# A change to a kernel

A Trainium2 kernel in raw Bass. Each change is traced through the code before it is run; then its result is given, and at the end why.

## The inputs

From the reference program:

~~~python
D_MODEL = 1024
BATCH = 1
SEQ = 1024
DEPTH = 1
D_MIX = D_MODEL
D_A = D_MIX // 2
D_B = D_MIX - D_A
HEAD_DIM = 64
N_GROUPS_A = D_A // HEAD_DIM
N_GROUPS_B = D_B // HEAD_DIM
K_SHORT = 3
K_CONFORMER = 31
K_FFN = 3
D_FF = 2816
D_IN = 3 * D_A + 2 * D_B
RMS_EPS = 1e-6
LN_EPS = 1e-5
DEPTH_2 = 2
N_A = DEPTH_2 // 2
N_B = DEPTH_2 - N_A
EXPAND = 2
A_WIDTH = EXPAND * D_MODEL
POOL_WINDOWS = (2, 4, 8, 16)
N_POOL_GROUPS = len(POOL_WINDOWS)
GROUP_WIDTH = A_WIDTH // N_POOL_GROUPS
N_HEADS = D_MODEL // HEAD_DIM
N_KV_HEADS = max(1, N_HEADS // 8)
GQA_GROUPS = N_HEADS // N_KV_HEADS
B_WIDTH = N_HEADS * HEAD_DIM
WINDOW = 128
BLOCK = 128
N_BUCKETS = 32
MAX_DISTANCE = 128
EPS = 1e-6
NEG_INF = -1e30
_drawn_inputs = setup_inputs
def setup_inputs(seed=0):
    out = dict(first_inputs(seed))
    for name, value in second_inputs(seed + 1).items():
        if name != "x":
            out[name + "_2"] = value
    return out
def setup_inputs(seed=0):
    import zlib
    import numpy as np
    out = dict(_drawn_inputs(seed))
    spreads = {}
    factors = {'conv_b_b': 4.085,
     'ln_b_b': 7.492,
     'norm_g_2': 4.152,
     'ada_b_2': 3.799,
     'a_scale_2': 3.038,
     'kv_norm_g_2': 8.0,
     'kv_ada_b_2': 8.0,
     'b_sinks_2': 64.0,
     'rel_bias_2': 3.25}
    for name, (base, spread) in spreads.items():
        noise = np.random.default_rng([zlib.crc32(name.encode()), seed]).standard_normal(out[name].shape)
        drawn = base * np.exp(spread * noise) if base else spread * noise
        out[name] = __import__('jax').numpy.asarray(drawn.astype(out[name].dtype))
    for name, factor in factors.items():
        out[name] = (out[name] * factor).astype(out[name].dtype)
    return out
~~~

## The kernel

This version passes the check below. Parts that the changes do not touch are left out, as marked.

~~~python
import math
from contextlib import ExitStack
import concourse.bass as bass
from concourse import mybir
P = 128
D = 1024
S = 1024
HALF = S // 2
KT = D // P
DM = 512
MT = DM // P
DFF = 2816
# ... lines 13 to 16 left out
HEADS, HD = 16, 64
# ... lines 18 to 101 left out
def build(nc, x_in, vec_in, slab_in, ada_in, c_in, rel_in, sink_in, row_scratch, skew_scratch, out):
# ... lines 103 to 105 left out
    with root:
        def sb(scope, name, shape, dt=f32):
            return scope.enter_context(nc.sbuf_tensor(name, shape, dt))
        def sem(name):
            return root.enter_context(nc.semaphore(name))
# ... lines 111 to 128 left out
        HH = sb(root, "norm_hi", [P, KT, S], f32r)
        HL = sb(root, "norm_lo", [P, KT, S], f32r)
        WH = [sb(root, f"w_hi{n}", [P, 1024], f32r) for n in range(6)]
        WL = [sb(root, f"w_lo{n}", [P, 1024], f32r) for n in range(6)]
        RAW = [sb(root, f"w_raw{n}", [P, 1024]) for n in range(2)]
        with ExitStack() as s:
            MYH = [sb(s, f"mix_y_hi{n}", [P, 2, S], f32r) for n in range(2)]
            MYL = [sb(s, f"mix_y_lo{n}", [P, 2, S], f32r) for n in range(2)]
            UB = [sb(s, f"glu{n}", [P, 1056]) for n in range(5)]
            rel = sb(s, "rel", [HEADS, BUCKETS])
            by_distance = sb(s, "by_distance", [HEADS, RLEN])
        with ExitStack() as s:
            sb(s, "below_rstd", [P, 7, S])
            RS = sb(s, "mix_rstd", [P, S])
        with ExitStack() as s:
            FYH = sb(s, "ffn_y_hi", [P, 3, S], f32r)
            FYL = sb(s, "ffn_y_lo", [P, 3, S], f32r)
            ADA = sb(s, "ada_raw", [P, 6, 1024])
            c_act = sb(s, "c_act", [P, D])
            SUM_PLAIN = ADA[:, 5, :]
        with ExitStack() as s:
            PH = sb(s, "pooled_hi", [P, 4, S], f32r)
            PL = sb(s, "pooled_lo", [P, 4, S], f32r)
            SZ = sb(s, "pool_gate", [P, 2, S])
            GYH = sb(s, "pool_y_hi", [P, 2, S], f32r)
            GYL = sb(s, "pool_y_lo", [P, 2, S], f32r)
            T = [sb(s, f"temp{n}", [P, 1044]) for n in range(3)]
        with ExitStack() as s:
            Q = sb(s, "q_then_o", [P, KT, S])
            KD = [sb(s, f"keys{n}", [P, S]) for n in range(2)]
            with ExitStack() as s2:
                BIAS = sb(s2, "bias", [P, 8, 2 * BLOCK])
                PB = [sb(s2, f"probs{n}", [P, 4, 2 * BLOCK + 1]) for n in range(4)]
                ZR = [sb(s2, "gate_raw", [P, S]), KD[0]]
            AYH = sb(s, "att_y_hi", [P, 2, S], f32r)
            AYL = sb(s, "att_y_lo", [P, 2, S], f32r)
            AZ = sb(s, "att_gate", [P, 2, S])
        V = [w[:, :].rearrange("p (b c) -> p b c", b=NB) for w in (WH[0], WL[0])]
        PT = [w[:, :].rearrange("p (k h q) -> p k (h q)", k=2, h=4) for w in (WH[1], WL[1])]
        VT = ZR[0]
        QP = Q[:, :, :].rearrange("p (n b) c -> p n (b c)", b=2)
        psum = root.enter_context(nc.psum_tensor("psum", [P, 8, 512], f32))
        bank = [psum[:, n, :] for n in range(8)]
        ACC = psum[:, 6:8, :].rearrange("p a b -> p (a b)")
        vec_ready = sem("vec_ready")
        x_ready = [sem(f"x_ready{n}") for n in range(8)]
        rel_ready, sink_ready = sem("rel_ready"), sem("sink_ready")
        setup_done = sem("setup_done")
        distance_blank, distance_done, rows_out, skew_out = (
            sem(n) for n in ("distance_blank", "distance_done", "rows_out", "skew_out"))
        bias_ready = [sem(f"bias_ready{n}") for n in range(4)]
        raw_ready = [sem(f"raw_ready{n}") for n in range(2)]
        keys_ready = sem("keys_ready")
        w_hi_done, slab_ready = sem("w_hi_done"), sem("slab_ready")
        tiles = sem("tiles")
        act_read, dve_read = sem("act_read"), sem("dve_read")
        dve_step = sem("dve_step")
        plain_hi, plain_lo, first_scaled, first_gate = (
            sem(n) for n in ("plain_hi", "plain_lo", "first_scaled", "first_gate"))
        slab1_half_hi, slab1_half_low = sem("slab1_half_hi"), sem("slab1_half_low")
        rstd_kept, gate_scaled, value_scaled = sem("rstd_kept"), sem("gate_scaled"), sem("value_scaled")
        tap_made, tap_added = sem("tap_made"), sem("tap_added")
        square_done, sum_done, stat_done, root_done, rstd_done = (
            sem(n) for n in ("square_done", "sum_done", "stat_done", "root_done", "rstd_done"))
        table_loaded = sem("table_loaded")
        squared_gain, rooted_gain = sem("squared_gain"), sem("rooted_gain")
        spread_done, rstd_copied = sem("spread_done"), sem("rstd_copied")
        ln_pre, ln_spread = sem("ln_pre"), sem("ln_spread")
        norm_done, hi_done, lo_done = sem("norm_done"), sem("hi_done"), sem("lo_done")
        pool_shifted, pool_low = sem("pool_shifted"), sem("pool_low")
        stream_normed, pool_normed, stream_gained = sem("stream_normed"), sem("pool_normed"), sem("stream_gained")
        glu_done, conv_done = sem("glu_done"), sem("conv_done")
        prod_done, my_done, my_hi, my_lo = sem("prod_done"), sem("my_done"), sem("my_hi"), sem("my_lo")
        ln_sum, ln_centred, ln_square, ln_added, ln_var, ln_root, ln_rstd, ln_scaled, ln_silu = (
            sem(n) for n in ("ln_sum", "ln_centred", "ln_square", "ln_added", "ln_var", "ln_root", "ln_rstd",
                             "ln_scaled", "ln_silu"))
        f_conv, f_silu, f_mul, f_hi, f_lo = (sem(n) for n in ("f_conv", "f_silu", "f_mul", "f_hi", "f_lo"))
        c_loaded, c_ready, ada_loaded, ada_summed, ada_read = (
            sem(n) for n in ("c_loaded", "c_ready", "ada_loaded", "ada_summed", "ada_read"))
        gains_done = sem("gains_done")
        p_done, p_hi, p_lo, gy_hi, gy_lo = (sem(n) for n in ("p_done", "p_hi", "p_lo", "gy_hi", "gy_lo"))
        v_turned, v_hi, v_split, ident_zero, ident_done = (
            sem(n) for n in ("v_turned", "v_hi", "v_split", "ident_zero", "ident_done"))
        scored, top_done, exp_done, inv_done, normed, turned, turned_hi, turned_split, mixed, o_read = (
# ... lines 213 to 219 stand in the diff
        def body(t, half=None):
            return t[:, 16:16 + S] if half is None else t[:, 16 + HALF * half:16 + HALF * half + HALF]
        def v(name, n=0):
            return vec[:, VEC[name] + n:VEC[name] + n + 1]
        MIX, FFN, FIN1, POOL, KV, ATT, FIN2 = range(7)
        SUMS_BEFORE = {MIX: 0, FFN: 1, POOL: 2, FIN1: 3, KV: 4, FIN2: 5}
        STATS_BEFORE = {MIX: 0, FFN: 1, POOL: 2, FIN1: 3, KV: 4, FIN2: 5}
        APPLIED_BEFORE = {FFN: 0, FIN1: 16, POOL: 16, KV: 32, ATT: 48, FIN2: 64}
        def squares(n, m):
            if n == FIN1:
                return c_act[:, hs(m % 2)]
            return body(UB[4] if n == MIX else T[0], m % 2)
        def quarter(q):
            return slice(HALF + HALF // 2 * q, HALF + HALF // 2 * (q + 1))
        def quarter_square(i):
            return body(T[0])[:, 256 * (i % 4):256 * (i % 4) + 256]
        def quarter_sum(q):
            return body(T[2])[:, quarter(q)]
        def quarter_sums(q, e):
            return 14 * SUMS_BEFORE[FIN2] + 7 + 7 * q + max(e, 1)
        STAT_AT = {FFN: 12, POOL: 11, KV: 12}
        LN_ORDER = [(half, 2 * pair + e) for pair in range(MT // 2) for half in range(2) for e in range(2)]
        def first_chunk(u):
            return 1 if (u % 16) // 2 == 0 else 0
        def chunks(u, chunk=0):
            return sum(2 - first_chunk(w) for w in range(u)) + max(0, chunk - first_chunk(u))
        def sum_place(n, half):
            return SUM_PLAIN[:, hs(half)] if n == FIN1 else body(T[2], half)
        POOL_LOWS = [(FFN, m) for m in (9, 11, 13)] + [(POOL, m) for m in (9, 12, 15)]
        POOL_LOWS += [(KV, m) for m in (9, 12, 15)] + [(ATT, m) for m in (1, 4, 10, 13)]
        def pool_lows(n, m):
            return sum(APPLIED_BEFORE[o] + i <= APPLIED_BEFORE[n] + m for o, i in POOL_LOWS)
        def dve_lows(n, m):
            return APPLIED_BEFORE[n] + m + 1 - pool_lows(n, m)
        def piece(n, m):
            if (n, m) in POOL_LOWS:
                at = HALF * (pool_lows(n, m) % 2)
                if n in (KV, ATT):
                    return PB[3][:, :, :].rearrange("p a b -> p (a b)")[:, 4 + at:4 + at + HALF]
                return T[1][:, 16 + at:16 + at + HALF]
            return bank[6 + m % 2]
        def values(n, group):
            return bank[4 + n].rearrange("p (b c) -> p b c", b=4)[:, :, HD * group:HD * group + HD]
        def mixed_part(side, part):
            cols = slice(2 * BLOCK * side, 2 * BLOCK * side + 2 * BLOCK)
            return bank[2][HD * part:HD * part + HD, cols].rearrange("p (a b) -> p a b", a=2)
        def mixed_place(w, side):
            group, sub = divmod(w, 16)
            return QP[HD * side:HD * side + HD, 2 * group:2 * group + 2, BLOCK * sub:BLOCK * sub + BLOCK]
        def query_tile(tile, half=None):
            pair = QP[:, tile // 2, :].rearrange("p (s b q) -> p s b q", b=2, q=HD)
            return pair[:, :, tile % 2, :] if half is None else pair[:, 8 * half:8 * half + 8, tile % 2, :]
        def by_window(row):
            return row.rearrange("p (s q) -> p s q", q=HD)
        def hidden(u):
            return max(0, 2 - u % 16) * HD
        def window_at(u):
            return HD if u % 2 else 1
        def sink_at(u):
            return slice(2 * BLOCK, 2 * BLOCK + 1) if u % 2 else slice(hidden(u), hidden(u) + 1)
        def window(u):
            return slice(window_at(u) + hidden(u), window_at(u) + WINDOW)
        def window_and_sink(u):
            return slice(HD + hidden(u), 2 * BLOCK + 1) if u % 2 else slice(hidden(u), 1 + WINDOW)
        def stat_bank(n, half):
            return bank[(6 if n == FIN1 else 4) + half]
        def spreads(n, half):
            return 2 * STATS_BEFORE[n] + half + 1
        def gain(n, k):
            if n == FFN:
                return v("ffn_g", k)
            if n == FIN1:
                return v("fin1_g", k)
            if n == FIN2:
                return v("fin2_g", k)
            at = KT * {POOL: 0, KV: 1, ATT: 2}[n] + k
            return gains[:, at:at + 1]
        def shift(n, k):
            if n not in (POOL, KV, ATT):
# ... lines 299 to 343 left out
        def _(gp):
            gp.wait_ge(setup_done, 1)
            def split(g, at, place, refill):
# ... lines 347 to 349 left out
                nc.gpsimd.tensor_tensor(WH[place][:, :], RAW[at % 2][:, :], zero[:, :].to_broadcast([P, 1024]),
                                        ALU.add).then_inc(w_hi_done, 1)
# ... lines 352 to 362 left out
            def piece_low(n, m):
# ... lines 364 to 366 left out
                if shift(n, k) is not None:
                    nc.gpsimd.tensor_tensor(src, src, shift(n, k).to_broadcast([P, HALF]), ALU.add).then_inc(pool_shifted, 1)
# ... lines 369 to 371 left out
            def sums(n, free=None, first=0, last=16):
# ... lines 373 to 375 left out
                for m in range(first, last):
                    half, k = divmod(m, 8)
                    dst = sum_place(n, half)
# ... lines 379 to 383 left out
                    nc.gpsimd.tensor_tensor(dst, squares(n, m - 1) if k == 1 else dst, squares(n, m), ALU.add
# ... lines 385 to 422 left out
            for j in range(MT):
# ... lines 424 to 432 left out
                for n in range(2):
                    gp.wait_ge(tap_made, 3 * j + n + 2)
                    nc.gpsimd.tensor_tensor(body(T[0]), body(T[0]), body(T[1]), ALU.add).then_inc(tap_added, 1)
# ... lines 436 to 497 left out
            def set_sinks(u):
                heads = sink_rows[:, 4 * (u // 16):4 * (u // 16) + 4]
                nc.gpsimd.tensor_tensor(PB[u % 4][:, :, sink_at(u)], heads.unsqueeze(2),
                                        zero[:, :].unsqueeze(2).to_broadcast([P, 4, 1]), ALU.add).then_inc(sink_set, 1)
# ... lines 502 to 518 left out
            gp.wait_ge(mixed, 32)
            straight(ATT_SLAB + 16, SLABS_USED)
            sums(FIN2, (az_done, 8), last=8)
            for q in range(2):
                for e in range(1, (8, 5)[q]):
# ... lines 524 to 526 left out
                    nc.gpsimd.tensor_tensor(quarter_sum(q), quarter_square(8 * q) if e == 1 else quarter_sum(q),
                                            quarter_square(8 * q + e), ALU.add).then_inc(sum_done, 1)
        @block.tensor
        def _(pe):
            def products(dst, terms):
                for n, (wh, wl, xh, xl) in enumerate(terms):
                    nc.tensor.matmul(dst, wh, xh, start=n == 0, stop=False)
                    nc.tensor.matmul(dst, wh, xl, start=False, stop=False)
                    last = nc.tensor.matmul(dst, wl, xh, start=False, stop=n == len(terms) - 1)
# ... lines 536 to 539 left out
            def columns(dst, terms):
                for b in range(4):
                    for n, (summed, weight) in enumerate(terms):
                        last = nc.tensor.matmul(dst[:, b:b + 1], summed[:, P * b:P * b + P], weight[:, 0:1],
                                                start=n == 0, stop=n == len(terms) - 1)
                return last
            def across(dst, half):
                for b in range(4):
                    last = nc.tensor.transpose(dst[:, P * b:P * b + P], stat_col[:, half, b:b + 1].to_broadcast([P, P]),
# ... lines 549 to 565 left out
            def gated_pair(t, g, norm, before=()):
                pe.wait_ge(slab_ready, g + 2)
                place = SLAB_PLACE[g]
                for half in range(2):
                    for reader, count in before:
                        pe.wait_ge(reader, count - 2 + 2 * half)
                    for k in range(KT):
# ... lines 573 to 583 left out
                        for n in range(2):
                            dst, wh, wl = bank[(t + 2 * half + n) % 4], WH[place + n][:, cols], WL[place + n][:, cols]
                            nc.tensor.matmul(dst, wh, xh, start=k == 0, stop=False)
                            nc.tensor.matmul(dst, wh, xl, start=False, stop=False)
                            last = nc.tensor.matmul(dst, wl, xh, start=False, stop=k == KT - 1)
# ... lines 589 to 804 left out
            def scores(u):
# ... lines 806 to 810 left out
                for pos in range(4):
                    rows = slice(HD * (pos // 2), HD * (pos // 2) + HD)
                    dst = bank[4 + 2 * (u % 2) + pos // 2]
                    last = nc.tensor.matmul(dst[:, 256 * (pos % 2) + lo:256 * (pos % 2) + WINDOW],
# ... lines 815 to 828 left out
            def mix_values(u):
# ... lines 830 to 832 left out
                if u >= 1:
                    pe.wait_ge(o_read, u)
# ... lines 835 to 840 left out
                last.then_inc(mixed, 1)
# ... lines 842 to 859 left out
            def mixed_read(j):
                if j == 2:
                    pe.wait_ge(o_read, 32)
# ... lines 863 to 877 left out
            def quarter_spread(q, dst):
                pe.wait_ge(rstd_done, 2 * STATS_BEFORE[FIN2] + 2 + q)
                for b in range(2):
                    last = nc.tensor.transpose(dst[:, P * b:P * b + P],
                                               stat_col[:, 1, 2 * q + b:2 * q + b + 1].to_broadcast([P, P]), ident[:, :])
                last.then_inc(spread_done, 1)
            for j in range(40):
# ... lines 885 to 899 left out
                dst = bank[(t + j) % 4] if j < 24 else bank[(t + j) % 4][:, 0:256]
                products(dst, [(WH[place + r][:, cols], WL[place + r][:, cols], yh[:, r, tokens], yl[:, r, tokens])
# ... lines 902 to 913 left out
        def _(act):
            loads = [0]
            def weight_hi(g, at, place, refill):
# ... lines 917 to 919 left out
                nc.scalar.copy(WH[place][:, :], RAW[at % 2][:, :]).then_inc(w_hi_done, 1)
# ... lines 921 to 944 left out
            def hi(n, m):
                half, k = divmod(m, 8)
                act.wait_ge(norm_done, APPLIED_BEFORE[n] + m + 1)
                if shift(n, k) is None:
                    nc.scalar.copy(HH[:, k, hs(half)], piece(n, m)).then_inc(hi_done, 1)
# ... lines 950 to 971 left out
            def read_tile(t, dst, func=ACT.Copy, scale=1.0):
                count, b = t if isinstance(t, tuple) else (t, t % 4)
                act.wait_ge(tiles, count + 1)
                nc.scalar.activation(dst, bank[b], func, scale=scale).then_inc(act_read, 1)
# ... lines 976 to 989 left out
            for m in range(16):
                plain(m)
                if m == 7:
                    act.wait_ge(raw_ready[1], 16)
                    for part in range(2):
                        nc.scalar.copy(WH[1][:, hs(part)], RAW[1][:, hs(part)]).then_inc(
# ... lines 996 to 1011 left out
            for half in range(2):
                act.wait_ge(first_scaled, half + 1)
                gate_sigmoid(half)
                nc.scalar.copy(RS[:, hs(half)], bank[4 + half]).then_inc(rstd_kept, 1)
# ... lines 1016 to 1039 left out
            for j in range(MT):
# ... lines 1041 to 1064 left out
                for half in range(2):
                    act.wait_ge(my_done, 2 * j + half + 1)
                    nc.scalar.copy(MYH[j // 2][:, j % 2, hs(half)], body(T[0], half)).then_inc(my_hi, 1)
# ... lines 1068 to 1072 left out
            for m, (half, j) in enumerate(LN_ORDER):
# ... lines 1074 to 1081 left out
                nc.scalar.copy(MYH[j // 2][:, j % 2, hs(half)], c).then_inc(my_hi, 1)
# ... lines 1083 to 1091 left out
            def ffn_tile(f, t, b0, free_slot, place, y_free, refill=None):
# ... lines 1093 to 1102 left out
                nc.scalar.copy(FYH[:, place, :], ACC).then_inc(f_hi, 1)
# ... lines 1104 to 1133 left out
            for half in range(2):
                act.wait_ge(f_mul, FT + half)
                act.wait_ge(tiles, POOL_TILE - 32 + 8 * half + 8)
                nc.scalar.copy(FYH[:, 2, hs(half)], bank[6 + half]).then_inc(f_hi, 1)
# ... lines 1138 to 1147 left out
            def pool_turn(g, first_turn=False):
# ... lines 1149 to 1154 left out
                for n in range(4):
# ... lines 1156 to 1159 left out
                    if first_turn and n == 1:
                        nc.scalar.copy(PH[:, 0, :], body(T[1])).then_inc(p_hi, 1)
# ... lines 1162 to 1171 left out
                    nc.scalar.copy(PH[:, n, :], body(T[1])).then_inc(p_hi, 1)
# ... lines 1173 to 1176 left out
                if first_turn:
                    for half in range(2):
                        mean_root(FIN1, half)
                refill(10, 12)
                refill(11, 12)
                def y_his(first, base, free):
                    act.wait_ge(tiles, free)
                    for m, (e, half) in enumerate(((0, 0), (1, 0), (0, 1), (1, 1))):
                        act.wait_ge(dve_read, base + m + 1)
                        nc.scalar.copy(GYH[:, e, hs(half)], body(T[1 + e], half)).then_inc(gy_hi, 1)
                y_his(0, d, t)
                for n in range(2):
                    act.wait_ge(dve_read, d + 4)
                    for half in range(2):
                        read_tile((t + 16 + 2 * n + half, (2 * n + half) % 4), SZ[:, n, hs(half)], ACT.Silu)
                for n in range(12, 15):
                    refill(n, 20)
                y_his(2, d + 20, t + 36)
                refill(15, 40)
            pool_turn(0, first_turn=True)
            with act.Fori(1, GROUPS) as g:
                pool_turn(g)
            t = ATT_TILE
            def key_copy(half, m):
                if m == 4:
                    read_tile(t + 2 * half + 1, VT[:, hs(half)])
                    return
                n, side = divmod(m, 2)
                ins = nc.scalar.copy(KD[n][HD * side:HD * side + HD, hs(half)],
                                     bank[(t + 2 * half) % 4][HD * n:HD * n + HD, :])
                if m == 3:
                    ins.then_inc(act_read, 1)
            def between_keys(m):
                if m == 7:
                    weight_his(ATT_SLAB + 2, ATT_SLAB + 4)
                if m == 10:
                    act.wait_ge(tiles, t + 2)
                if 10 <= m < 15:
                    key_copy(0, m - 10)
            norm_after_down(KV, 384, between_keys)
            def read_query(t, tile, half):
                act.wait_ge(tiles, t + 1)
                nc.scalar.activation(query_tile(tile, half), by_window(bank[t % 4]), ACT.Copy, scale=HD ** -0.5
                                     ).then_inc(act_read, 1)
            def load_bias(n):
                group, b = divmod(n, 2)
                act.dma_start(BIAS[HD * b:HD * b + HD, 4 * group:4 * group + 4, 0:WINDOW],
                              bass.AP(skew_scratch.tensor, skew_scratch.offset + (8 * group + b) * RLEN * P + BLOCK - 1,
                                      [[RLEN - 1, HD], [2 * RLEN * P, 4], [1, WINDOW]])).then_inc(bias_ready[n], 16)
            for m in range(16):
                if m == 8:
                    act.wait_ge(tiles, t + 4)
                hi(ATT, m)
                if m in (1, 4):
                    weight_his(ATT_SLAB + 4 + m // 4, ATT_SLAB + 5 + m // 4)
                if 8 <= m < 13:
                    key_copy(1, m - 8)
            act.wait_ge(skew_out, 16)
            for n in range(4):
                load_bias(n)
            t = Q_TILE
            for n in range(4):
                for j, (e, half) in enumerate([(0, 0), (1, 0), (0, 1), (1, 1)] if n == 0 else
                                              [(0, 0), (0, 1), (1, 0), (1, 1)]):
                    if n < 3:
                        read_query(t + 4 * n + j, 2 * n + e, half)
                    if n == 0 and j % 2:
                        weight_his(ATT_SLAB + 6 + j // 2, ATT_SLAB + 7 + j // 2)
            for n in range(2):
                act.wait_ge(v_turned, n + 1)
                for group in range(2):
                    nc.scalar.copy(V[group][:, 4 * n:4 * n + 4, 0:HD], values(n, group)).then_inc(v_hi, 1)
            for u in range(32 + 4):
                if u < 4:
                    read_query(Q_TILE + 12 + u, 6 + u // 2, u % 2)
                if u in (7, 15, 23, 31):
                    n = (7, 15, 23, 31).index(u)
                    read_tile((Z_TILE + n, 3), ZR[n // 2][:, hs(n % 2)])
# ... lines 1255 to 1262 stand in the diff
                        act.wait_ge(turned, chunks(w, chunk + 1))
                        nc.scalar.copy(PT[0][:, chunk, :], bank[chunk]).then_inc(turned_hi, 1)
                if u < 32:
                    act.wait_ge(sink_set, 19 if u == 16 else u + 1)
                    for pos in range(4):
                        act.wait_ge(top_done, 4 * u + pos + 1)
                        probs = PB[u % 4][:, pos, window_and_sink(u)]
                        ins = nc.scalar.activation(probs, probs, ACT.Exp,
                                                   bias=neg_top[:, u % 4, pos:pos + 1], scale=-1.0,
                                                   accum_out=total[:, u % 4, pos:pos + 1])
                    ins.then_inc(exp_done, 1)
                if u == 32:
                    act.wait_ge(act_read, 216)
                    for e in range(2):
                        nc.scalar.activation(ZR[e][:, :], ZR[e][:, :], ACT.Silu).then_inc(az_ready, 1)
                if u == 33:
                    for e in range(2):
                        act.wait_ge(az_done, e + 1)
                        nc.scalar.copy(by_window(AYH[:, e, :]), query_tile(e)).then_inc(ay_hi, 1)
            act.wait_ge(o_read, 32)
            t = Z_TILE + 4
            for n in range(1, 4):
                for e in range(2):
                    act.wait_ge(az_done, 2 * n - 1 + e)
                    for half in range(2):
                        m = 2 * e + half
                        read_tile((t + m, 4 + m if n == 1 else (t + m) % 4), AZ[:, e, hs(half)], ACT.Silu)
                act.wait_ge(tiles, Z_TILE + (48 if n == 3 else 8 + 16 + 20 * (n - 1)))
                for e in range(2):
                    act.wait_ge(az_done, 2 * n + e + 1)
                    nc.scalar.copy(by_window((HH if n == 3 else AYH)[:, e, :]), query_tile(2 * n + e)).then_inc(ay_hi, 1)
                t += 20
            act.wait_ge(az_done, 8)
            load_roots()
            for m in range(8):
                act.wait_ge(dve_read, 432 + 8 + m + 1)
                square(FIN2, m)
            mean_root(FIN2, 0)
            def quarter_root(q):
                act.wait_ge(stat_done, 2 * STATS_BEFORE[FIN2] + 2 + q)
                nc.scalar.activation(stat_col[:, 1, 2 * q:2 * q + 2], psum[:, 6:8, 0] if q else bank[5][:, 0:2], ACT.Sqrt,
                                     bias=eps[:, 0:1], scale=1.0 / D).then_inc(root_done, 1)
            for i in range(16):
                q, e = divmod(i, 8)
                act.wait_ge(dve_read, 432 + 24 + i + 1)
                act.wait_ge(sum_done, quarter_sums((i - 4) // 8, (i - 4) % 8) if i > 3 else quarter_sums(-1, 7))
                nc.scalar.activation(quarter_square(i), X[:, e, quarter(q)], ACT.Square).then_inc(square_done, 1)
                if i == 12:
                    quarter_root(0)
            quarter_root(1)
        @block.vector
        def _(dve):
            steps = [0]
            def step(ins):
                steps[0] += 1
                ins.then_inc(dve_step, 1)
                dve.wait_ge(dve_step, steps[0])
            def rstd(n, half):
                dve.wait_ge(root_done, 2 * STATS_BEFORE[n] + half + 1)
                nc.vector.reciprocal(stat_col[:, half, :], stat_col[:, half, :]).then_inc(rstd_done, 1)
            def scaled(n, m):
                half, k = divmod(m, 8)
                if k == 0:
                    dve.wait_ge(spread_done, spreads(KV if n == ATT else n, half))
                if (n, m) in POOL_LOWS:
                    if pool_lows(n, m) > 2:
                        dve.wait_ge(pool_low, pool_lows(n, m) - 2)
                elif m >= 2 or n == ATT:
                    dve.wait_ge(lo_done, dve_lows(n, m - 2))
                nc.vector.scalar_tensor_tensor(piece(n, m), X[:, k, hs(half)], gain(n, k), bank[4 + half],
                                               ALU.mult, ALU.mult).then_inc(norm_done, 1)
            def low(n, m):
                if (n, m) in POOL_LOWS:
                    return
                half, k = divmod(m, 8)
                dve.wait_ge(hi_done, APPLIED_BEFORE[n] + m + 1)
                src = piece(n, m)
                if shift(n, k) is None:
                    ins = nc.vector.tensor_tensor(HL[:, k, hs(half)], src, HH[:, k, hs(half)].bitcast(f32), ALU.subtract)
                else:
                    ins = nc.vector.scalar_tensor_tensor(HL[:, k, hs(half)], src, shift(n, k),
                                                         HH[:, k, hs(half)].bitcast(f32), ALU.add, ALU.subtract)
                ins.then_inc(lo_done, 1)
# ... lines 1346 to 1371 left out
            def add_down(t, b0, d, gate=None, behind=None):
                dve.wait_ge(dve_read, d)
                for j in range(16):
# ... lines 1375 to 1378 left out
                    if gate is None:
                        ins = nc.vector.tensor_tensor(part, src, part, ALU.add)
                    else:
                        ins = nc.vector.scalar_tensor_tensor(part, src, mods[:, gate + e:gate + e + 1], part,
                                                             ALU.mult, ALU.add)
                    ins.then_inc(dve_read, 1)
# ... lines 1385 to 1412 left out
            def first_sum(m):
# ... lines 1414 to 1419 left out
                dst = body(T[2], half)
                nc.vector.tensor_tensor(dst, squares(MIX, m - 1) if k == 1 else dst, squares(MIX, m), ALU.add
# ... lines 1422 to 1445 left out
            def conv_taps(first, last):
                for n in range(first, last):
# ... lines 1448 to 1451 left out
                    if tap == 0:
# ... lines 1453 to 1455 left out
                        step(nc.vector.tensor_scalar(ACC, window, w, v("conv_b_b", j), ALU.mult, ALU.add))
                    elif tap < TAPS - 1:
                        step(nc.vector.scalar_tensor_tensor(ACC, window, w, ACC, ALU.mult, ALU.add))
                    else:
                        nc.vector.scalar_tensor_tensor(body(UB[(j + 4) % 5]), window, w, ACC, ALU.mult, ALU.add
                                                       ).then_inc(conv_done, 1)
            def ln_sums(n):
                dve.wait_ge(conv_done, n + 1)
                dve.wait_ge(rstd_kept, 2)
                for half in range(2):
# ... lines 1466 to 1468 left out
                    nc.vector.tensor_tensor(body(UB[3], half) if n == MT - 1 else acc, body(UB[4], half) if n == 1 else acc,
                                            body(UB[(n + 4) % 5], half), ALU.add).then_inc(ln_pre, 1)
# ... lines 1471 to 1476 left out
            def add_out(n, behind=None):
                if n:
                    dve.wait_ge(dve_read, 16 * n)
                for m in range(16):
# ... lines 1481 to 1483 left out
                    nc.vector.tensor_tensor(part, bank[(OUT_TILE + m) % 4], part, ALU.add).then_inc(dve_read, 1)
                    if behind:
                        behind(m)
            def centre(m):
# ... lines 1488 to 1490 left out
                nc.vector.scalar_tensor_tensor(c, bank[4 + half], -1.0 / DM, c, ALU.mult, ALU.add).then_inc(ln_centred, 1)
# ... lines 1492 to 1505 left out
            def ln_add(half, j):
                dst = body(T[2], half)
# ... lines 1508 to 1510 left out
                nc.vector.tensor_tensor(dst, body(UB[3], 0) if j == 1 else dst, body(UB[3], j % 2), ALU.add
# ... lines 1512 to 1539 left out
            nc.vector.tensor_scalar(gain_sq[:, :], gain_sq[:, :], 1e-6, None, ALU.add).then_inc(squared_gain, 1)
# ... lines 1541 to 1546 left out
            def ffn_conv(f, a, first_step, taps, free=True, last=False):
# ... lines 1548 to 1550 left out
                ins = nc.vector.tensor_scalar(ACC, T[0][:, 15:15 + S], taps(0), None, ALU.mult)
                ins.then_inc(dve_step, 1)
                dve.wait_ge(dve_step, first_step + 1)
                ins = nc.vector.scalar_tensor_tensor(ACC, T[0][:, 16:16 + S], taps(1), ACC, ALU.mult, ALU.add)
                ins.then_inc(dve_step, 1)
                dve.wait_ge(dve_step, first_step + 2)
                nc.vector.scalar_tensor_tensor(ACC, T[0][:, 17:17 + S], taps(2), ACC, ALU.mult, ALU.add
# ... lines 1558 to 1569 left out
            def ada_products(turn, at, count):
                dve.wait_ge(ada_loaded, 16 * turn + 16)
                dve.wait_ge(ada_read, turn + 1)
                for n in range(count):
                    ins = nc.vector.tensor_tensor_reduce(out=ADA[:, n, :], in0=ADA[:, n, :], in1=c_act[:, :], scale=1.0,
                                                         scalar=0.0, op0=ALU.mult, op1=ALU.add,
                                                         accum_out=ada_sum[:, n:n + 1])
                ins.then_inc(ada_summed, 1)
                dve.wait_ge(ada_summed, turn + 1)
                nc.vector.tensor_tensor(mods[:, bass.ds(at, count)], ada_sum[:, 0:count],
                                        vec[:, bass.ds(VEC["ada_b"] + at, count)], ALU.add).then_inc(ada_read, 1)
# ... lines 1581 to 1601 left out
            for at, scale, base_col in ((0, SCALE0, VEC["norm2_g"]), (KT, SCALEKV, VEC["kv_g"]),
                                        (2 * KT, SCALE1, VEC["norm2_g"] + KT)):
                nc.vector.scalar_tensor_tensor(gains[:, at:at + KT], mods[:, scale:scale + KT], 1.0,
                                               vec[:, base_col:base_col + KT], ALU.add, ALU.mult).then_inc(gains_done, 1)
# ... lines 1606 to 1627 left out
            for g in range(GROUPS):
                w = POOL_WINDOWS[g]
                t, a, d = POOL_TILE + 56 * g, 128 + 16 * g, 240 + 40 * g
                for n in range(4):
                    dve.wait_ge(act_read, a + 2 * n + 2)
                    if n:
                        dve.wait_ge(p_lo, 4 * g + n)
                    elif g:
                        dve.wait_ge(gy_lo, 8 * g)
                    order = [1, 2, 1, 2] if g % 2 else [2, 1, 2]
                    src, width = 0, 1
                    for m in range(g + 1):
                        dst = order[m]
                        step(nc.vector.tensor_tensor(body(T[dst]), body(T[src]), T[src][:, 16 - width:16 - width + S],
                                                     ALU.add))
                        src, width = dst, 2 * width
                    edge = w - 1
                    step(nc.vector.scalar_tensor_tensor(T[1][:, 16:16 + S], T[src][:, 16:16 + S], 1.0 / w,
                                                        T[0][:, 16:16 + S], ALU.mult, ALU.subtract))
                    step(nc.vector.tensor_tensor(T[1][:, 16:16 + edge], T[src][:, 16:16 + edge], inv_count[:, 0:edge],
                                                 ALU.mult))
                    nc.vector.tensor_tensor(T[1][:, 16:16 + edge], T[1][:, 16:16 + edge], T[0][:, 16:16 + edge],
                                            ALU.subtract).then_inc(p_done, 1)
                    dve.wait_ge(p_hi, 4 * g + n + 1)
                    nc.vector.tensor_tensor(PL[:, n, :], body(T[1]), PH[:, n, :].bitcast(f32), ALU.subtract
                                            ).then_inc(p_lo, 1)
                if g == 0:
                    for half in range(2):
                        rstd(FIN1, half)
                def group_y(first, t0, gates_read, d0):
                    for half in range(2):
                        for e in range(2):
                            m = 2 * half + e
                            dve.wait_ge(tiles, t0 + m + 1)
                            dve.wait_ge(act_read, gates_read)
                            nc.vector.scalar_tensor_tensor(body(T[1 + e], half), bank[m], v("a_scale", 4 * g + first + e),
                                                           SZ[:, e, hs(half)], ALU.mult, ALU.mult).then_inc(dve_read, 1)
                        for e in range(2):
                            m = 2 * half + e
                            dve.wait_ge(gy_hi, 8 * g + 2 * first + m + 1)
                            nc.vector.tensor_tensor(GYL[:, e, hs(half)], body(T[1 + e], half),
                                                    GYH[:, e, hs(half)].bitcast(f32), ALU.subtract).then_inc(gy_lo, 1)
                group_y(0, t + 12, a + 12, d)
                if g == 0:
                    for m in range(16):
                        norm_stream(FIN1, m)
                    dve.wait_ge(stream_normed, 16)
                add_down(t + 20, 0, d + 4, GATE0)
                group_y(2, t + 36, a + 16, d + 20)
                if g == GROUPS - 1:
                    dve.wait_ge(gy_lo, 8 * GROUPS)
                add_down(t + 40, 0, d + 24, GATE0,
                         behind=(lambda j: apply_early(KV, j)) if g == GROUPS - 1 else None)
            apply(KV, 16 - STAT_AT[KV])
            apply(ATT)
            dve.wait_ge(sink_ready, 16)
            for b in range(2):
                rows = slice(HD * b, HD * b + HD)
                nc.vector.tensor_scalar(sink_rows[rows, :], sinks[rows, :].rearrange("p (n b) -> p n b", b=2)[:, :, b],
                                        -1.0, None, ALU.mult).then_inc(sink_negated, 1)
            for n in range(2):
                for group in range(2):
                    dve.wait_ge(v_hi, 2 * n + 2)
                    nc.vector.tensor_tensor(V[group][:, 4 * n:4 * n + 4, HD:2 * HD], values(n, group),
                                            V[group][:, 4 * n:4 * n + 4, 0:HD].bitcast(f32), ALU.subtract
                                            ).then_inc(v_split, 1)
            def soften(u):
                group, rest = divmod(u, 16)
                r, lo = u % 4, hidden(u)
                if rest == 0:
                    for b in range(2):
                        dve.wait_ge(bias_ready[2 * group + b], 16)
                dve.wait_ge(scored, u + 1)
                if u >= 4:
                    dve.wait_ge(turned, chunks(u - 3))
                if u == 0:
                    dve.wait_ge(sink_negated, 2)
                for pos in range(4):
                    at = 4 * group + pos
                    scores = bank[4 + 2 * (u % 2) + pos // 2][:, 256 * (pos % 2) + lo:256 * (pos % 2) + WINDOW]
                    nc.vector.tensor_tensor_reduce(out=PB[r][:, pos, window(u)], in0=scores,
                                                   in1=BIAS[:, at, lo:WINDOW], scale=-1.0,
# ... lines 1710 to 1720 stand in the diff
                        dve.wait_ge(az_ready, e + 1)
                        dve.wait_ge(o_read, 16)
                    else:
                        dve.wait_ge(act_read, 212 + 4 * n + 2 * e + 2)
                    z = ZR[e][:, :] if n == 0 else AZ[:, e, :]
                    nc.vector.tensor_tensor(query_tile(2 * n + e), query_tile(2 * n + e), by_window(z), ALU.mult
                                            ).then_inc(az_done, 1)
            def gated_lo(n):
                for e in range(2):
                    dve.wait_ge(ay_hi, 2 * n + e + 1)
                    yh, yl = (HH, HL) if n == 3 else (AYH, AYL)
                    nc.vector.tensor_tensor(by_window(yl[:, e, :]), query_tile(2 * n + e),
                                            by_window(yh[:, e, :].bitcast(f32)), ALU.subtract).then_inc(ay_lo, 1)
            for u in range(32 + 4):
                if u < 32:
                    soften(u)
                if u == 35:
                    gated_lo(0)
                if 1 <= u < 33:
                    r = (u - 1) % 4
                    dve.wait_ge(exp_done, u)
                    nc.vector.reciprocal(total[:, r, :], total[:, r, :]).then_inc(inv_done, 1)
                if u >= 4:
                    keep_mixed(u - 4)
                if u == 33:
                    gated(0)
                if 3 <= u < 35:
                    w = u - 3
                    for chunk in range(first_chunk(w), 2):
                        dve.wait_ge(turned_hi, chunks(w, chunk + 1))
                        nc.vector.tensor_tensor(PT[1][:, chunk, :], bank[chunk], PT[0][:, chunk, :].bitcast(f32),
                                                ALU.subtract).then_inc(turned_split, 1)
            dve.wait_ge(o_read, 32)
            for n in range(1, 3):
                first = Z_TILE + 8 + 20 * (n - 1)
                add_down(first, first, 400 + 16 * (n - 1), GATE1)
                gated(n)
                gated_lo(n)
            gated(3)
            gated_lo(3)
            first = Z_TILE + 48
            def quarter_rstd(q):
                dve.wait_ge(root_done, 2 * STATS_BEFORE[FIN2] + 2 + q)
                columns = stat_col[:, 1, 2 * q:2 * q + 2]
                nc.vector.reciprocal(columns, columns).then_inc(rstd_done, 1)
            def quarter_norm(q, e):
                if e == 0:
                    dve.wait_ge(spread_done, spreads(FIN2, 1) + q)
                part = X[:, e, quarter(q)]
                nc.vector.scalar_tensor_tensor(part, part, gain(FIN2, e), bank[5 - q][:, 0:256], ALU.mult, ALU.mult
                                               ).then_inc(stream_normed, 1)
            for j in range(40):
                half, e = min(j // 16, 1), j % 8
                if j % 8 == 0:
                    dve.wait_ge(dve_read, 432 + j)
                dve.wait_ge(tiles, first + j + 1)
                part = X[:, e, hs(half) if j < 24 else quarter((j - 24) // 8)]
                src = bank[(first + j) % 4] if j < 24 else bank[(first + j) % 4][:, 0:256]
                nc.vector.scalar_tensor_tensor(part, src, mods[:, GATE1 + e:GATE1 + e + 1], part,
                                               ALU.mult, ALU.add).then_inc(dve_read, 1)
                if j == 19:
                    rstd(FIN2, 0)
                if 21 <= j < 29:
                    norm_stream(FIN2, j - 21)
                if j == 38:
                    quarter_rstd(0)
            for e in range(3):
                quarter_norm(0, e)
            quarter_rstd(1)
            for e in range(3, 8):
                quarter_norm(0, e)
            for e in range(8):
                quarter_norm(1, e)
def kernel(x, norm_mix_g, w_in, conv_a_w, conv_b_w, conv_b_b, ln_b_g, ln_b_b, w_out, norm_ffn_g, w_gate, w_up,
           conv_ffn_w, w_down, norm_final_g, c_2, norm_g_2, ada_w_2, ada_b_2, a_w_in_2, a_w_group_2, a_scale_2,
           a_w_out_2, kv_norm_g_2, kv_ada_w_2, kv_ada_b_2, w_kv_2, b_w_in_2, b_sinks_2, b_w_out_2, rel_bias_2,
           final_g_2):
    import numpy as np
    import concourse.bacc as bacc
# ... lines 1800 to 1869 left out
~~~

## The check

Each version is built for the chip and then run in the instruction-level simulator with its race detector on. The run must end, and the outputs must be finite and agree with the reference within bounds. A version can fail by a data race, a semaphore race, a deadlock, NaN or inf, wrong values, a read of memory that it has not written, or a refusal by the build. The simulator fills memory that was never written with NaN and refuses most reads of bytes that still belong to an earlier tile.

## Change 1, to the kernel above

~~~diff
--- before.py
+++ after.py
@@ -213,7 +213,7 @@
             sem(n) for n in ("scored", "top_done", "exp_done", "inv_done", "normed", "turned",
                              "turned_hi", "turned_split", "mixed", "o_read"))
         sink_negated, sink_set, az_ready = sem("sink_negated"), sem("sink_set"), sem("az_ready")
-        mixed_copied = sem("mixed_copied")
+        mixed_copied, mixed_moved = sem("mixed_copied"), sem("mixed_moved")
         az_done, ay_hi, ay_lo, out_done = sem("az_done"), sem("ay_hi"), sem("ay_lo"), sem("out_done")
         def hs(half):
             return slice(HALF * half, HALF * half + HALF)
@@ -1255,8 +1255,7 @@
                 if u >= 4:
                     w = u - 4
                     act.wait_ge(mixed, w + 1)
-                    for side in range(2):
-                        nc.scalar.copy(mixed_place(w, side), mixed_part(side, 1)).then_inc(mixed_copied, 1)
+                    nc.scalar.copy(mixed_place(w, 1), mixed_part(1, 1)).then_inc(mixed_copied, 1)
                 if 3 <= u < 35:
                     w = u - 3
                     for chunk in range(first_chunk(w), 2):
@@ -1710,11 +1709,13 @@
                                                    scalar=sink_rows[:, at:at + 1], op0=ALU.add, op1=ALU.min,
                                                    accum_out=neg_top[:, r, pos:pos + 1]).then_inc(top_done, 1)
             def keep_mixed(w):
-                for side in range(2):
-                    dve.wait_ge(mixed_copied, 2 * w + side + 1)
-                    dst = mixed_place(w, side)
-                    ins = nc.vector.tensor_tensor(dst, mixed_part(side, 0), dst, ALU.add)
-                ins.then_inc(o_read, 1)
+                first, second = mixed_place(w, 0), mixed_place(w, 1)
+                dve.wait_ge(mixed, w + 1)
+                nc.vector.tensor_copy(first, mixed_part(0, 1)).then_inc(mixed_moved, 1)
+                dve.wait_ge(mixed_copied, w + 1)
+                nc.vector.tensor_tensor(second, mixed_part(1, 0), second, ALU.add)
+                dve.wait_ge(mixed_moved, w + 1)
+                nc.vector.tensor_tensor(first, mixed_part(0, 0), first, ALU.add).then_inc(o_read, 1)
             def gated(n):
                 for e in range(2):
                     if n == 0:
~~~

### Trace

1. The diff, hunk by hunk.
   - Hunk 1 adds semaphore `mixed_moved`.
   - Hunk 2, ACT loop over `u`: the two copies of `mixed_part(side, 1)` become one, side 1 only; `mixed_copied` now rises by 1 per window, not 2.
   - Hunk 3, DVE `keep_mixed`: it waits on `mixed`, copies `mixed_part(0, 1)` into `first` (incrementing `mixed_moved`), waits `mixed_copied`, adds side 1, waits `mixed_moved`, adds side 0 and increments `o_read`. The buffers are bank 2 and `Q` through `QP`.

2. Hunk 1: one more name. `sem(name)` enters `nc.semaphore` on `root`. The printed list holds on the order of 120 semaphores, and the Trainium skill gives 256 per NeuronCore. One more fits unless the omitted lines add very many.

3. Addresses in bank 2. `mixed_part(side, part)` is `bank[2][HD * part:HD * part + HD, cols]`, with `cols = slice(2 * BLOCK * side, 2 * BLOCK * side + 2 * BLOCK)`.
   - `mixed_part(0, 0)`: partitions 0-63, columns 0-255.
   - `mixed_part(0, 1)`: partitions 64-127, columns 0-255.
   - `mixed_part(1, 0)`: partitions 0-63, columns 256-511.
   - `mixed_part(1, 1)`: partitions 64-127, columns 256-511.

   Each row has 512 fp32, which is one whole bank. Part 1 lies in quadrants 2 and 3, part 0 in quadrants 0 and 1.

4. Operand legality. `tensor_copy(first, mixed_part(0, 1))` reads PSUM from partition 64 and writes SBUF partitions 0-63: 64 partitions by 2 by 128 elements on both sides. It has one fp32 input, on the DVE, which can read PSUM. The adds have one PSUM and one SBUF input each, so the limit of one PSUM tensor input holds. No shape or engine fault appears.

5. Semaphore counts. Window w = 0 (u = 4): ACT adds 1 to `mixed_copied`, DVE waits for 1; DVE's copy makes `mixed_moved` 1 and it waits for 1. Window 15 (u = 19): both waits are for 16, after 16 increments. Window 31 (u = 35): both wait for 32. `mixed` is incremented once per `mix_values(u)`, so `mixed >= w + 1` holds on both engines after that window. `o_read` still rises once per window. Each printed wait has a single source of increments; another user of `mixed_copied` in an omitted line cannot be excluded.

6. Could the new waits form a cycle? At u = 4, DVE runs `soften(4)`, the reciprocal after `exp_done >= 4`, then `keep_mixed(0)`. ACT posts the fourth `exp_done` at its u = 3, and its u = 4 copy needs only `mixed >= 1`. In `mix_values` PE needs `o_read` only for later windows (`pe.wait_ge(o_read, u)`), and `mixed_read` waits for it after the last window. The new DVE wait on `mixed` was already implied by the old wait on ACT's copy, so no new cross-engine edge arises that could close a cycle.

7. Is `first` valid when it is read? `tensor_copy` writes it, and the add reads it after `mixed_moved >= w + 1`. The skill says the DVE drain alone does not make a same-engine read-after-write safe; the semaphore supplies that order here. `second` is written by ACT and read after `mixed_copied >= w + 1`. Both are closed.

8. Does DVE now overwrite queries that another engine still needs? For w = 0, `first` is `QP[0:64, 0:2, 0:128]`, i.e. query tiles 0 to 3. ACT wrote those before the loop; PE reads them in `scores(0)`, whose results feed the softmax, the turn and then `mix_values(0)`. `mixed >= 1` therefore follows those accesses. For w = 16, `QP` rows 2 and 3 were filled by `read_query` for tiles 4 to 7, the last at u = 3, long before. For the reuse of bank 2, PE waits `o_read`, which follows DVE's reads and, through `mixed_copied`, ACT's read. That is closed too.

9. What orders ACT's remaining copy against DVE's new copy? ACT at u = 4:
   `act.wait_ge(mixed, w + 1)`
   `nc.scalar.copy(mixed_place(w, 1), mixed_part(1, 1))`
   DVE at u = 4:
   `dve.wait_ge(mixed, w + 1)`
   `nc.vector.tensor_copy(first, mixed_part(0, 1))`
   Both start on the same event, `mixed = 1`. ACT reads bank 2, partitions 64-127, columns 256-511; DVE reads bank 2, partitions 64-127, columns 0-255. The bytes are disjoint, but the bank and both quadrants are the same.

10. Does any other wait separate the two? Before `keep_mixed(0)` DVE's latest tie to ACT is `exp_done >= 4`, posted at ACT's u = 3, before the copy in question. `dve.wait_ge(mixed_copied, w + 1)` comes after the DVE copy. In the other direction ACT waits on nothing that DVE's copy posts: the printed waits on `mixed_moved` are DVE's own. A middle window, w = 15, has the same form: `mixed >= 16` releases both, and `exp_done >= 19` is from ACT's u = 18. At w = 31, u = 35, there is no reciprocal at all and DVE's ties are older still.

11. Does a pair of reads count? The Trainium skill's PSUM page says every pairing of two different engines on one bank and 32-partition quadrant collides, ScalarE read with VectorE read included, also on disjoint columns; different quadrants are clean. In the old code DVE read only part 0 (quadrants 0-1) while ACT read part 1 (quadrants 2-3), so that overlap was harmless. The neighbouring value split, `dve.wait_ge(v_hi, 2 * n + 2)`, likewise holds DVE until both ACT reads of a bank end. The new copy moves DVE into ACT's quadrants with no such wait.

12. DVE's later accesses: `mixed_part(1, 0)` and `mixed_part(0, 0)` are in quadrants 0-1, after `mixed_copied`; they do not collide with ACT.

13. Weighing. Counts, operands, write-read order and bank reuse hold. The fault is the unordered pair of ACT and DVE reads of bank 2, partitions 64-127, in all 32 windows, first possible at w = 0. No hang or missing write comes ahead of it. The forecast is a PSUM bank conflict; the remaining doubt is whether the check flags two reads.

Verdict before the run: it fails with a data race (chance of passing: 12 in 100).

### Result

The version failed with a data race.

~~~text
PsumBankConflict: PSUM bank conflict (core 0): Activation READ(psum) and the earlier DVE READ(psum) both use PSUM bank 2, partitions 64-95, and nothing orders them: the earlier instruction is DVE instruction #1221 and engine Activation is only synchronized with DVE instructions through #1211.
Prior Instruction I-12297 : DVE TensorCopy wait:S[mixed]>=1 out=[dt.float32@q_then_o_set:[[8192, 64], [2048, 2], [1, 128]]] in=[dt.float32@psum_set+263168:[[4096, 64], [1, 256]]]  update:S[mixed_moved]++1
Current Instruction I-9799 : ACT TensorCopy wait:S[mixed]>=1 out=[dt.float32@q_then_o_set+524288:[[8192, 64], [2048, 2], [1, 128]]] in=[dt.float32@psum_set+263424:[[4096, 64], [1, 256]]]  update:S[mixed_copied]++1
~~~

## Trying a fix

Steps 9 to 11 found it: ACT I-9799 and DVE I-12297 both wait only on `mixed`>=1, reading bank 2 at +263424 and +263168, partitions 64-95 in the message. ACT knows DVE only through #1211, not #1221. The DVE copy must follow `mixed_copied`.

~~~diff
--- before.py
+++ after.py
@@ -1711,7 +1711,6 @@
             def keep_mixed(w):
                 first, second = mixed_place(w, 0), mixed_place(w, 1)
-                dve.wait_ge(mixed, w + 1)
+                dve.wait_ge(mixed_copied, w + 1)
                 nc.vector.tensor_copy(first, mixed_part(0, 1)).then_inc(mixed_moved, 1)
-                dve.wait_ge(mixed_copied, w + 1)
                 nc.vector.tensor_tensor(second, mixed_part(1, 0), second, ALU.add)
                 dve.wait_ge(mixed_moved, w + 1)
~~~

ACT's copy waits for `mixed` and then raises `mixed_copied`, so one wait puts the DVE copy after both PE and ACT. The next window's ACT read follows the DVE reads through `o_read`, PE and `mixed`. Counts stay at one per window, and ACT's copy needs nothing from this `keep_mixed`, so no cycle appears. The remaining risk is a hidden fault in the reused `Q` bytes or in a left-out line; it looks small. Chance of passing: 93 in 100.

The patched version passed the check.

The pass confirms that putting the DVE copy behind ACT's copy removes the reported conflict, and no second fault shows; the patched version was not run on a chip. It cures the fault and keeps the copy on DVE, giving up its overlap with ACT's copy. "must follow `mixed_copied`" is too strong: making ACT wait for the DVE copy would also order the pair.

## Why change 1 failed

The deciding rule is the Trainium skill's PSUM page: two engines on one bank and 32-partition quadrant collide, reads included, even at disjoint columns. That page measured error notifications and wrong data for ScalarE against VectorE reads, so an overlap on a chip would do harm (not run). Before the change, DVE read only part 0 here, in the two quadrants that ACT's copies leave alone.

The trace in hindsight. The forecast before the run was right, and steps 9 to 11 decided it.

One clause of step 10 is false: at w = 31 DVE's ties to ACT are not "older still". DVE's wait on `turned_hi` at u = 34 reaches ACT's u = 34, the pass just before the copy, as in the middle windows. The pair is still unordered, so the conclusion stands.

The doubt left in step 13, whether two reads are flagged, is settled: the message names `READ(psum)` on both sides. Step 2 leaned on left-out lines for the semaphore total, and step 5 for other users of `mixed_copied`; neither bore on the result.

To carry over. When a PSUM access moves from one engine to another, compare its bank and 32-partition quadrants with every read and write of the other engines that nothing orders before or after it. Disjoint columns and read-only access do not make the pair safe.
